# A change to a kernel

A Trainium2 kernel in Tile. Each change is traced through the code before it is run; then its result is given, and at the end why.

## The inputs

From the reference program:

~~~python
D_MODEL = 1024
BATCH = 1
SEQ = 256
DEPTH = 2
CTX_LEN = 256
GRID_W = 64
M_WIDTH = D_MODEL // 2
M_HEAD_DIM = 128
M_HEADS = M_WIDTH // M_HEAD_DIM
N_WIDTH = D_MODEL - M_WIDTH
N_HEAD_DIM = 64
N_HEADS = N_WIDTH // N_HEAD_DIM
MIX_WIDTH = M_WIDTH + N_WIDTH
G_COLS = 4 * M_HEADS
Q_COLS = 2 * M_WIDTH + N_WIDTH
KV_COLS = 2 * M_WIDTH + G_COLS + 2 * N_WIDTH
N_IN = Q_COLS + KV_COLS
CONV_WIDTH = 3
CHUNK = 128
WIN_H = 8
WIN_W = 16
ROPE_AXIS_DIM = M_HEAD_DIM // 2
ROPE_BASE = 10000.0
N_EXPERTS = 16
N_GROUPS = 4
EXPERTS_PER_GROUP = N_EXPERTS // N_GROUPS
TOP_K = 2
MOE_D_FF = 512
NORM_EPS = 1e-6
F_BIAS_LO = 3.0
F_BIAS_HI = 6.0
kernel_name = "hybrid_mlstm_natten_grouped_moe_dit"
_drawn_inputs = setup_inputs
def setup_inputs(seed: int = 0) -> dict:
    key = jax.random.key(seed)
    ks = jax.random.split(key, 24)
    f32 = jnp.float32
    def nrm(k, shape, s):
        return jax.random.normal(k, shape, f32) * s
    gate_base = jnp.concatenate([jnp.zeros((M_HEADS,), f32), jnp.linspace(F_BIAS_LO, F_BIAS_HI, M_HEADS),
                                 jnp.zeros((M_HEADS,), f32), jnp.linspace(F_BIAS_LO, F_BIAS_HI, M_HEADS)])
    return {
        "x": nrm(ks[0], (BATCH, SEQ, D_MODEL), 1.0),
        "c": nrm(ks[1], (BATCH, D_MODEL), 1.0),
        "ctx": nrm(ks[2], (BATCH, CTX_LEN, D_MODEL), 1.0),
        "c_ctx": nrm(ks[3], (D_MODEL,), 1.0),
        "ada_w": nrm(ks[4], (DEPTH, D_MODEL, 6 * D_MODEL), 0.5 * D_MODEL ** -0.5),
        "ada_b": nrm(ks[5], (DEPTH, 6 * D_MODEL), 0.02),
        "norm1_w": 1.0 + nrm(ks[6], (DEPTH, D_MODEL), 0.02),
        "w_in": nrm(ks[7], (DEPTH, D_MODEL, N_IN), D_MODEL ** -0.5),
        "conv_w": nrm(ks[8], (DEPTH, CONV_WIDTH, 2 * M_WIDTH), CONV_WIDTH ** -0.5),
        "conv_b": nrm(ks[9], (DEPTH, 2 * M_WIDTH), 0.02),
        "gate_b": gate_base[None, :] + nrm(ks[10], (DEPTH, G_COLS), 0.1),
        "mnorm_w": 1.0 + nrm(ks[11], (DEPTH, M_WIDTH), 0.02),
        "rpb": nrm(ks[12], (DEPTH, N_HEADS, 2 * WIN_H - 1, 2 * WIN_W - 1), 0.1),
        "w_out": nrm(ks[13], (DEPTH, MIX_WIDTH, D_MODEL), MIX_WIDTH ** -0.5),
        "norm2_w": 1.0 + nrm(ks[14], (DEPTH, D_MODEL), 0.02),
        "router_w": nrm(ks[15], (D_MODEL, N_EXPERTS), D_MODEL ** -0.5),
        "router_b": nrm(ks[16], (N_EXPERTS,), 0.01),
        "exp_w1": nrm(ks[17], (DEPTH, N_EXPERTS, D_MODEL, MOE_D_FF), D_MODEL ** -0.5),
        "exp_w3": nrm(ks[18], (DEPTH, N_EXPERTS, D_MODEL, MOE_D_FF), D_MODEL ** -0.5),
        "exp_w2": nrm(ks[19], (DEPTH, N_EXPERTS, MOE_D_FF, D_MODEL), MOE_D_FF ** -0.5),
        "final_norm_w": 1.0 + nrm(ks[20], (D_MODEL,), 0.02),
    }
def setup_inputs(seed=0):
    import zlib
    import numpy as np
    out = dict(_drawn_inputs(seed))
    spreads = {}
    factors = {'norm1_w': 8.0, 'conv_b': 44.52, 'mnorm_w': 5.593, 'rpb': 8.0, 'final_norm_w': 8.817}
    for name, (base, spread) in spreads.items():
        noise = np.random.default_rng([zlib.crc32(name.encode()), seed]).standard_normal(out[name].shape)
        drawn = base * np.exp(spread * noise) if base else spread * noise
        out[name] = jnp.asarray(drawn.astype(out[name].dtype))
    for name, factor in factors.items():
        out[name] = (out[name] * factor).astype(out[name].dtype)
    return out
~~~

## The kernel

This version passes the check below. Parts that the changes do not touch are left out, as marked.

~~~python
import itertools
from contextlib import nullcontext
import numpy as np
import concourse.bass as bass
import concourse.tile as tile
from concourse import mybir
from concourse.bass import ds
F32 = mybir.dt.float32
F32R = mybir.dt.float32r
BF = mybir.dt.bfloat16
I32 = mybir.dt.int32
AF = mybir.ActivationFunctionType
# ... lines 13 to 16 left out
P = 128
D = 1024
KT = D // P
SEQ = 256
T = 512
DEPTH = 2
NIN = 3600
HM = 4
NE = 16
# ... lines 26 to 29 left out
T2, T4 = 8, 3
# ... lines 31 to 34 left out
def bcast(ap, shape):
    return ap.to_broadcast(shape)
def weave(main, fill, per):
    due = 0.0
    for i, _ in enumerate(main):
        due += per(i) if callable(per) else per
        while due >= 1:
            due -= 1
            if next(fill, None) is None:
                due = -1e9
    for _ in fill:
# ... lines 46 to 48 left out
        for _ in g:
# ... lines 50 to 58 left out
    for _ in gen:
        pass
class Stream:
# ... lines 62 to 64 left out
    def preload(self, n):
        while n and self.units:
            self.raws.append(self.K.load(self.units.pop(0)))
            n -= 1
    def next(self, ahead=None):
        ahead = self.ahead if ahead is None else ahead
        while len(self.parts) < 1 + ahead and (self.raws or self.units):
            if not self.raws:
                self.preload(1)
            self.parts.append(self.K.split(self.raws[0], 2 * self.q))
            self.q ^= 1
            if not self.q:
                self.raws.pop(0)
        return self.parts.pop(0)
class Kernel:
# ... lines 80 to 84 left out
    def constants(self):
# ... lines 86 to 116 left out
        slots = self.work.tile([P, 512], F32, name="slots_f", tag="t2", bufs=T2)[:, :P]
        nc.gpsimd.iota(slots, pattern=[[1, P]], base=0, channel_multiplier=0,
                       allow_small_or_imprecise_dtypes=True)
        self.slots = p.tile([P, P], F32, name="slots")
        nc.vector.tensor_copy(self.slots, slots)
# ... lines 122 to 134 left out
                                             ap=[[0, P], [1, NE]]))
    def row_bcast(self, name, off, n):
        t = self.a[name].tensor
        return bass.AP(tensor=t, offset=self.a[name].offset + off, ap=[[0, P], [1, n]])
    def load_x(self, g):
        self.nc.sync.dma_start(self.X[:, g], self.a["x" if g > 1 else "ctx"][g % 2 * P:(g % 2 + 1) * P])
    def load(self, src):
        pool = self.raws[self.nraw % len(self.raws)]
        self.nraw += 1
        t = pool.tile([P, 4, 512], F32, name="raw")
        self.nc.sync.dma_start(t, src.rearrange("(k p) n -> p k n", p=P))
        return t
    def split(self, raw, k, n=2):
        pool = self.hilos[self.nhilo % len(self.hilos)]
        self.nhilo += 1
        hi = pool.tile([P, 2, 512], F32R, name="whi")
        lo = pool.tile([P, 2, 512], F32R, name="wlo")
        self.nc.scalar.copy(hi[:, :n], raw[:, k:k + n])
        self.nc.vector.tensor_tensor(lo[:, :n], raw[:, k:k + n], hi[:, :n].bitcast(F32), op=ALU.subtract)
        return hi, lo
    def ps(self, dt=F32):
        return self.psum.tile([P, 512], dt, name="ps")
    def ada_raws(self, l, c):
        w = self.a["ada_w"]
        return [self.load(w[l, h * 512:(h + 1) * 512, c * 512:(c + 1) * 512]) for h in range(2)]
    def ada_bias(self, l, c, n, step):
        src = self.a["ada_b"]
        b = self.work.tile([P, 512], F32, name="abias", bufs=1)
        self.nc.gpsimd.memset(b, 0.0)
        self.nc.sync.dma_start(b[0:2 * n], bass.AP(tensor=src.tensor, offset=src.offset + l * 6 * D + c * 512,
                                                     ap=[[step * 512, n], [0, 2], [1, 512]]))
        return b
    def ada_chunk(self, acc, raws, i, first, last):
        for k in range(KT):
            q = k % 4
            self.nc.tensor.matmul(acc[q * 32:(q + 1) * 32], self.svec[:, k, 30 - 2 * i:62 - 2 * i],
                                  raws[k // 4][:, k % 4, :], start=first and k < 4, stop=last and k >= 4,
                                  tile_position=(0, 32 * q), skip_group_check=True)
    def ada_norm1(self, l, out, raws):
# ... lines 174 to 179 left out
        for half in range(2):
            b = self.ada_bias(l, half, 2, 2)
            acc = self.ps()
            for i in range(2):
                c = 2 * i + half
                self.ada_chunk(acc, raws[c] if c in raws else self.ada_raws(l, c), i, i == 0, i == 1)
                if i == 0:
                    yield True
            part = self.work.tile([P, 512], F32, name="part", tag="t2", bufs=T2)
            nc.vector.tensor_tensor(part, acc, b, op=ALU.add)
            ps = acc
            for j in range(4):
                nc.tensor.matmul(ps[:, 4 * j:4 * j + 4], part[:, j * P:(j + 1) * P], self.selrow[:, 0:4],
# ... lines 193 to 196 left out
            nc.vector.scalar_tensor_tensor(A[:, k:k + 4], p3[:, :, 1], 1.0, bcast(n1[:, k:k + 4, None], [P, 4, 2]),
                                           op0=ALU.add, op1=ALU.mult)
            yield True
    def ada_rows(self, l):
# ... lines 201 to 207 left out
        part = self.work.tile([P, 512], F32, name="part", tag="t2", bufs=T2)
        nc.vector.tensor_tensor(part, acc, b, op=ALU.add)
        ps = acc
        nc.tensor.matmul(ps[:32], self.selrow, part, start=True, stop=True)
        nc.scalar.copy(self.mods[:32], ps[:32])
        nc.vector.tensor_tensor(self.mods[32:64], ps[:32], self.mods[:32].bitcast(F32), op=ALU.subtract)
    def mod_bcast(self, mods, m, half, r):
        j = 2 * (m - 2) + half
        ps = self.ps()
        i = 2 * j + r
        self.nc.tensor.matmul(ps, bcast(self.modselr[:, i:i + 1], [64, P]), mods, start=True, stop=True)
        return ps
    def rstd(self, src, n, width, name):
        nc = self.nc
        ss = self.work.tile([P, 16], F32, name="ss" + name)
        junk = self.work.tile([P, 1024], F32, name="junk", tag="t4", bufs=T4)
        for i in range(n):
            nc.scalar.activation(junk[:, :width], src(i), AF.Square, accum_out=ss[:, i:i + 1])
# ... lines 226 to 233 left out
        for half in range(2):
# ... lines 235 to 305 left out
        w = v8(self.raw.tile([P, 4, 512], F32, name="raw"))
        nc.sync.dma_start(w, self.a["w_gates"][l])
        yield True
        hi = v8(self.hilo.tile([P, 2, 512], F32R, name="whi"))
# ... lines 310 to 312 left out
        ps = self.ps()
# ... lines 314 to 320 left out
    def conv(self, l, accs, dst, ctx, k_side):
        nc, w = self.nc, self.work
        g0 = 0 if ctx else 1
        Y = []
        for i, ps in enumerate(accs):
            j = 4 * k_side + i
            src = ps.rearrange("p (g t) -> p g t", g=2)[:, g0:2]
# ... lines 328 to 352 left out
    def gates(self, l, got):
        nc, w, m = self.nc, self.work, self.mix
        ps = got[0]
        gb = w.tile([64, 2], F32, name="gb")
        nc.gpsimd.dma_start(gb, self.a["gate_cols"][l])
        I = w.tile([P, 512], F32, name="gI", tag="t2", bufs=T2)[:64]
# ... lines 359 to 367 left out
        R = 36
        I, Fr = I[:R], Fr[:R]
# ... lines 370 to 433 left out
    def mlstm_head(self, h, lat_only):
# ... lines 435 to 437 left out
        tiles = (2, 3) if lat_only else (0, 1, 2, 3)
# ... lines 439 to 441 left out
        for d in range(2):
# ... lines 443 to 453 left out
            wt = w.tile([P, 4, 1], F32, name="wtok", bufs=4)
# ... lines 455 to 522 left out
    def attention(self, l, tiles, done):
# ... lines 524 to 526 left out
        def scores(g, h):
# ... lines 528 to 531 left out
            if lat and h % 4 == 0:
                self.B = w.tile([P, 64, 4, 4], F32, name="rpbt", tag="t4", bufs=T4)
                src = self.a["rpb_rows"]
# ... lines 535 to 578 left out
        ps, ts, later = {}, {}, []
# ... lines 580 to 590 left out
    def transposed(self, src, dst_hi, dst_lo, s, full=None):
        nc = self.nc
        n = src.shape[1] // P
        for kg in range(0, n, 4):
            m = min(4, n - kg)
            pt = self.ps()
            for j in range(m):
                nc.tensor.transpose(pt[:, j * P:(j + 1) * P], src[:, (kg + j) * P:(kg + j + 1) * P], self.ident)
            p3 = pt[:, :m * P].rearrange("p (k t) -> p k t", k=m)
            nc.scalar.copy(dst_hi[:, kg:kg + m, s], p3)
            nc.vector.tensor_tensor(dst_lo[:, kg:kg + m, s], p3, dst_hi[:, kg:kg + m, s].bitcast(F32),
                                    op=ALU.subtract)
    def mixer(self, l):
        nc, tc, a = self.nc, self.tc, self.a
        last = l == DEPTH - 1
        tiles = (2, 3) if last else (0, 1, 2, 3)
        tok = slice(256, 512) if last else slice(0, 512)
        mp = lambda n, side=None: tc.tile_pool(name=f"{n}{l}", bufs=1, side=side, reuse_waits="tile")
        with mp("mixA") as m:
# ... lines 610 to 617 left out
            if l == 0:
                got = []
                st = self.win_stream(l, (C_Q, C_MK, C_MV, C_NQ, C_NK, C_NV, C_MO))
                self.front = got, self.proj_gates(l, got), st
            got, pg, st = self.front
            with tc.tile_pool(name=f"rawF{l}", bufs=2, reuse_waits="tile") as rawF, \
                    tc.tile_pool(name=f"hiloF{l}", bufs=1, reuse_waits="tile") as hiloF:
                self.raws = [self.raw, rawF, self.raw, rawF, self.raw]
                self.hilos = [self.hilo, hiloF, self.hilo]
                with tc.issue_after(self.yread.ins) if l else nullcontext():
                    self.mixer_front(l, got, pg, st, tok)
            self.raws, self.hilos = [self.raw], [self.hilo]
            with mp("mixN") as mn:
                self.mixn = mn
                self.winmask = mn.tile([P, 4, 64], F32, name="winmask")
                nc.gpsimd.dma_start(self.winmask, a["k_win"])
# ... lines 634 to 640 left out
                def ev_nq(acc):
                    for i, ps in enumerate(acc):
                        nc.scalar.activation(self.nqT[:, i, tok], ps[:, tok], AF.Copy, scale=0.125)
                def ev_nk(acc):
                    for i, ps in enumerate(acc):
                        nc.vector.tensor_copy(self.nkT[:, i], ps)
# ... lines 647 to 652 stand in the diff
                self.rawB = self.open_right("rawB", l, RAWB)
                self.raws = [self.raw, self.rawB] * 3 + [self.rawB]
                self.nraw = 0
                mt = []
                def head_norm(g):
                    hs = self.hsum[:, g].rearrange("p (h e) -> p h e", h=4)
                    r = self.rstd(lambda i: hs[:, i], 4, 128, "mh")
                    nc.vector.tensor_tensor(hs, hs, bcast(r[:, 0:4, None], [P, 4, P]), op=ALU.mult)
                def ev_mo(g, ps):
                    t = self.work.tile([P, 512], F32, name="mot", tag="t2", bufs=T2)
# ... lines 663 to 665 left out
                def mo():
                    proj = self.proj_tok(st, tiles, ev_mo)
                    next(proj)
# ... lines 669 to 671 left out
                    for _ in proj:
                        yield True
                    mt.extend((m.tile([P, KT, 512], F32R, name="hh"), m.tile([P, KT, 512], F32R, name="hl")))
                    for g in tiles:
                        self.transposed(self.hsum[:, g], mt[0][:, 0:4], mt[1][:, 0:4], slice(g * P, (g + 1) * P))
                        yield True
                def natt_done(g, no):
                    self.dump(f"mix{l}_{g}", no)
                    s = slice(g * P, (g + 1) * P)
                    self.transposed(no, mt[0][:, 4:8], mt[1][:, 4:8], s)
                fill = alternate(self.ada_rows(l), mo())
                self.fill, self.ada_next = iter(()), {}
                if not last:
                    self.fill = self.ada_norm1(l + 1, self.ada_out, self.ada_next)
                    fill = chain(fill, itertools.islice(self.fill, 2))
                weave(self.attention(l, tiles, natt_done), fill,
                      lambda i: 1 if i < 11 else 0.7 if last else 0.5)
            self.moeA = self.open_right("moeA", l, 1)
# ... lines 690 to 694 left out
    def mixer_front(self, l, got, pg, st, tok):
# ... lines 696 to 715 left out
        if l == 0:
# ... lines 717 to 724 left out
            R = {0: self.ada_raws(0, 0)}
# ... lines 726 to 758 left out
        rows = False
        for _ in q:
            rows = rows or next(gates) == "rows"
        for i, _ in enumerate(k):
            if i == 0:
                next(convs[0])
            for _ in range(l + 1):
                rows = rows or next(gates) == "rows"
        while not rows:
            rows = next(gates) == "rows"
        for i, _ in enumerate(v):
# ... lines 770 to 776 left out
    def next_front(self, l):
        got = []
        st = self.win_stream(l, (C_Q, C_MK, C_MV, C_NQ, C_NK, C_NV, C_MO))
        st.preload(1)
        self.front = got, self.proj_gates(l, got), st
    def out_proj(self, l, tiles, mh, ml, pool):
# ... lines 783 to 809 left out
        for k2 in range(4):
            part = st.next()
# ... lines 812 to 819 left out
        parts = [st.next() for _ in range(4)]
# ... lines 821 to 826 left out
        for n, g in enumerate(tiles):
# ... lines 828 to 842 left out
    def open_right(self, name, l, bufs):
        p = self.tc.tile_pool(name=f"{name}{l}", bufs=bufs, side="right", reuse_waits="tile")
        self.right.append(p)
        return p.__enter__()
# ... lines 847 to 852 stand in the diff
        kinds = (0,) if l else (1, 0)
        self.ss2 = m.tile([P, 2, 4], F32, name="ss2")
        self.r2 = m.tile([P, 4], F32, name="rstd2")
        self.logits = m.tile([P, 4, NE], F32, name="logits")
        self.A2 = {r: self.X[:, 0] if l else m.tile([P, D], F32, name=f"A2{r}") for r in kinds}
        self.S2 = {r: self.X[:, 1] if l else m.tile([P, D], F32, name=f"S2{r}") for r in kinds}
        if l:
            self.h2h = m.tile([P, nt, D], F32R, name="h2h")
# ... lines 861 to 867 stand in the diff
            nc.gpsimd.dma_start(self.A2[r], self.row_bcast("norm2_w", l * D, D))
        cols = self.ps()
        for b in range(4):
            nc.tensor.matmul(cols[:, b * 16:b * 16 + 16], self.mods[:, b * P:(b + 1) * P], self.modselr, start=True,
# ... lines 872 to 875 left out
        for half in range(2):
            k = slice(half * 4, half * 4 + 4)
            i = 2 * half
            nc.vector.tensor_copy(S[:, k], c3[:, :, 4 + i:6 + i])
            nc.vector.scalar_tensor_tensor(A[:, k], c3[:, :, 8 + i:10 + i], 1.0, bcast(n2[:, k, None], [P, 4, 2]),
                                           op0=ALU.add, op1=ALU.mult)
        self.rwA = {}
        for r in kinds:
            self.rwA[r] = m.tile([P, KT, 32], F32, name=f"rwA{r}")
            nc.vector.tensor_tensor(self.rwA[r], self.rw, bcast(A[:, :, r:r + 1], [P, KT, 32]), op=ALU.mult)
# ... lines 886 to 891 left out
        for r in range(2):
            nc.tensor.matmul(cols[:, 128 + r * NE:128 + (r + 1) * NE], bcast(part[:, r:r + 1], [P, P]),
# ... lines 894 to 896 left out
    def norm2_mods(self, r):
        nc = self.nc
        for half in range(2):
            s = slice(half * 512, (half + 1) * 512)
            nc.vector.scalar_tensor_tensor(self.A2[r][:, s], self.mod_bcast(self.mods, 4, half, r), 1.0,
                                           self.A2[r][:, s], op0=ALU.add, op1=ALU.mult)
            nc.scalar.copy(self.S2[r][:, s], self.mod_bcast(self.mods, 3, half, r))
    def norm2_logits(self, l, g, square=None):
# ... lines 905 to 907 left out
        for kg in range(2):
# ... lines 909 to 912 left out
            hT.append(w.tile([P, 4, P], F32, name="h2T", tag="t2", bufs=T2))
            self.turned = (nc.scalar.copy if kg else nc.vector.tensor_copy)(hT[kg], pt.rearrange("p (k t) -> p k t", k=4))
# ... lines 915 to 917 left out
        nc.vector.tensor_scalar(q[:, 0:1], self.ss2[:, 0, g:g + 1], 1.0 / D, EPS, op0=ALU.mult, op1=ALU.add)
        nc.vector.scalar_tensor_tensor(q[:, 1:2], self.ss2[:, 1, g:g + 1], 1.0 / D, q[:, 0:1], op0=ALU.mult, op1=ALU.add)
# ... lines 920 to 925 left out
        part = w.tile([P, 512], F32, name="lpart", tag="t2", bufs=T2)[:, :P]
# ... lines 927 to 931 left out
    def norm2_rows(self, l, g):
        nc, w = self.nc, self.work
        r, i = int(g < 2), g - 2 if l else g
        h2 = w.tile([P, D], F32, name="h2", tag="t4", bufs=T4)
        for half in range(2):
            s = slice(half * 512, (half + 1) * 512)
            nc.vector.scalar_tensor_tensor(h2[:, s], self.X[:, g, s], self.r2[:, g:g + 1], self.A2[r][:, s], op0=ALU.mult,
                                           op1=ALU.mult)
            (nc.vector if half else nc.gpsimd).tensor_tensor(h2[:, s], h2[:, s], self.S2[r][:, s], op=ALU.add)
        if l:
            nc.scalar.copy(self.h2h[:, i], h2)
            nc.vector.tensor_tensor(self.h2l[:, i], h2, self.h2h[:, i].bitcast(F32), op=ALU.subtract)
        else:
            nc.sync.dma_start(self.hd[i * P:(i + 1) * P], h2)
    def weights(self, l):
        w13 = lambda e, h: [self.a[n][l, e, h * 512:(h + 1) * 512, :] for n in ("exp_w1", "exp_w3")] if e < NE else []
        yield from w13(0, 0)
        yield from w13(0, 1)
        for e in range(NE):
            yield from w13(e + 1, 0)
            for h in range(2):
                yield self.a["exp_w2"][l, e, :, h * 512:(h + 1) * 512]
            yield from w13(e + 1, 1)
    def prefetch(self, n):
        while len(self.loaded) < n:
            u = next(self.units, None)
            if u is None:
                break
            self.loaded.append(self.load(u))
    def take(self, n):
        self.prefetch(n)
        u, self.loaded = self.loaded[:n], self.loaded[n:]
        return u
    def moe(self, l):
        nc, tc, a = self.nc, self.tc, self.a
        tiles = (2, 3) if l else (0, 1, 2, 3)
        nt = len(tiles)
        with tc.tile_pool(name=f"moe{l}", bufs=1, reuse_waits="tile") as m, \
                tc.tile_pool(name=f"moe2{l}", bufs=2, reuse_waits="tile") as m2, \
                tc.tile_pool(name=f"raw{l}", bufs=RAW2, reuse_waits="tile") as raw2, \
                tc.tile_pool(name=f"hilo{l}", bufs=HILO2, reuse_waits="tile") as hilo2:
            self.m, self.m2 = m, m2
            self.raws = [self.rawB] * RAWB + [self.raw] * RAW + [raw2] * RAW2
            self.hilos = [self.hilo] * 2 + [hilo2] * HILO2
            self.nraw = self.nhilo = 0
            self.units, self.loaded = self.weights(l), []
            self.prefetch(len(self.raws))
            with tc.issue_after(self.scored.ins):
                next(self.fill, None)
            R = self.route(l, self.logits[:, :nt], nt)
            self.mb5, self.side = {}, []
            def mod5():
                for r in ((0,) if l else (1, 0)):
                    self.mb5[r] = self.X[:, 0] if l else self.moeA.tile([P, D], F32, name="S20" if r else "S21")
                    for half in range(2):
                        nc.scalar.copy(self.mb5[r][:, half * 512:(half + 1) * 512],
                                       self.mod_bcast(self.mods, 5, half, r))
            if l:
                self.experts_groups(l, nt, R, mod5)
                self.final()
                self.overflow_groups(l, nt, R)
# ... lines 993 to 1012 stand in the diff
    def route(self, l, lg, nt):
        nc, m, w = self.nc, self.m, self.work
        V = nc.vector
        sh = [P, nt, NE]
        t = lambda name, shape=sh: m.tile(shape, F32, name=name)
        col = lambda ap, n=NE: bcast(ap[:, :, None], [P, nt, n])
        mx, sm = t("r_mx", [P, nt]), t("r_sm", [P, nt])
        sc, sel = t("r_sc"), t("r_sel")
        V.tensor_reduce(mx, lg, axis=AX.X, op=ALU.max)
        V.tensor_tensor(sc, lg, col(mx), op=ALU.subtract)
        nc.scalar.activation(sc, sc, AF.Exp)
        V.tensor_reduce(sm, sc, axis=AX.X, op=ALU.add)
        V.reciprocal(sm, sm)
        V.tensor_tensor(sc, sc, col(sm), op=ALU.mult)
        V.tensor_tensor(sel, sc, bcast(self.rb[:, None, :], sh), op=ALU.add)
# ... lines 1028 to 1033 left out
        V.tensor_reduce(gs.rearrange("p t g -> p (t g)"), pr, axis=AX.X, op=ALU.max)
        V.tensor_reduce(mx, gs, axis=AX.X, op=ALU.max)
        V.tensor_tensor(key[:, :, :4], gs, col(mx, 4), op=ALU.is_equal)
        V.tensor_tensor(key[:, :, :4], key[:, :, :4], bcast(self.rank16[:, None, 0:4], [P, nt, 4]), op=ALU.mult)
        V.tensor_reduce(k1, key[:, :, :4], axis=AX.X, op=ALU.max)
        V.tensor_tensor(gs, key[:, :, :4], col(k1, 4), op=ALU.is_equal)
        sm4, low = t("r_sm4"), t("r_low", [P, nt, 4])
        o, b4 = sm4.rearrange("p t (g e) -> p (t g) e", g=4), [P, nt * 4, 4]
        V.tensor_scalar(low, gs, 1.0, -NEG, op0=ALU.subtract, op1=ALU.mult)
        V.tensor_tensor(o, s4, bcast(gs.rearrange("p t g -> p (t g)")[:, :, None], b4), op=ALU.mult)
        V.tensor_tensor(o, o, bcast(low.rearrange("p t g -> p (t g)")[:, :, None], b4), op=ALU.add)
        O = t("r_o", [P, 2, nt, NE])
        for c in range(2):
            V.tensor_reduce(mx, sm4, axis=AX.X, op=ALU.max)
            V.tensor_tensor(key, sm4, col(mx), op=ALU.is_equal)
            V.tensor_tensor(key, key, bcast(self.rank16[:, None, :], sh), op=ALU.mult)
            V.tensor_reduce(k1, key, axis=AX.X, op=ALU.max)
# ... lines 1051 to 1059 left out
        both, wt = t("r_both", [P, 2, nt * NE]), t("r_wt", [P, 2, nt])
# ... lines 1061 to 1075 left out
        slot = t("r_slot", [P, 2, nt])
# ... lines 1077 to 1088 left out
        return dict(slot=slot, val=val, cnt=cnt)
# ... lines 1090 to 1104 left out
    def route_groups(self, nt, gs, O, wt, key, pp):
# ... lines 1106 to 1111 left out
        V.tensor_reduce(cm, pp[:, 128:132], axis=AX.X, op=ALU.max)
# ... lines 1113 to 1115 left out
        for i in range(2):
            V.tensor_tensor(key, O[:, i], bcast(wt[:, i, :, None], [P, nt, NE]), op=ALU.mult)
# ... lines 1118 to 1122 left out
    def dispatch(self, nt, R, rnd, tag):
        nc, m = self.nc, self.m
        pd = self.ps()
        n = 0
        for c in range(2):
            slot = R["slot"][:, c]
            if rnd:
                less = m.tile([P, nt], F32, name="less")
                nc.vector.tensor_scalar(less, slot, float(rnd * P), None, op0=ALU.subtract)
                slot = less
            oh = self.work.tile([P, nt, P], F32R, name="oh", tag="t2", bufs=T2)
            nc.vector.tensor_tensor(oh, bcast(self.slots[:, None, :], [P, nt, P]), bcast(slot[:, :, None], [P, nt, P]),
                                    op=ALU.is_equal)
            for i in range(nt):
                mm = nc.tensor.matmul(pd[:, :4 * NE], oh[:, i], R["val"][:, i, c].rearrange("p f e -> p (f e)"),
                                      start=n == 0, stop=n == 2 * nt - 1)
                n += 1
        self.routed_mm = mm
        d = m.tile([P, 4, NE], F32, name="disp" + tag)
        nc.vector.tensor_copy(d, pd[:, :4 * NE].rearrange("p (f e) -> p f e", f=4))
        z = m.tile([P, 2, NE], F32, name="dispz" + tag)
        nc.vector.tensor_scalar(z, d[:, 0:2], 0.0, float(BIG), op0=ALU.is_equal, op1=ALU.mult)
        idx = m.tile([P, 2, NE], I32, name="idx" + tag)
# ... lines 1146 to 1152 stand in the diff
                                          bounds_check=ntok - 1, oob_is_err=False)
    def scatter(self, yd, idx, ntok, src):
        s = self.nc.gpsimd.indirect_dma_start(out=yd, out_offset=bass.IndirectOffsetOnAxis(ap=idx, axis=0),
                                              in_=src, in_offset=None, bounds_check=2 * ntok - 1, oob_is_err=False)
        return s
    def expert_in(self, x, acc):
# ... lines 1159 to 1161 left out
        for h in range(2):
            w13 = self.take(2)
            for q in range(2):
                for i, ps in enumerate(acc):
# ... lines 1166 to 1173 left out
    def expert_act(self, acc, gate):
        nc, m2 = self.nc, self.m2
        s = self.work.tile([P, FF], F32, name="s1", tag="t2", bufs=T2)
# ... lines 1177 to 1180 left out
        self.transposed(s, ah, al, slice(0, P))
        return ah, al
    def expert_out(self, aT, py, start, stop):
# ... lines 1184 to 1186 left out
        for half in range(2):
            for k2 in range(2):
                hi, lo = self.split(w2[half], k2 * 2)
                for kk in range(2):
                    k = k2 * 2 + kk
                    nc.tensor.matmul(py[half], ah[:, k], hi[:, kk], start=start and k == 0, stop=False)
                    nc.tensor.matmul(py[half], al[:, k], hi[:, kk], start=False, stop=False)
                    nc.tensor.matmul(py[half], ah[:, k], lo[:, kk], start=False, stop=stop and k == 3)
                self.aside()
    def aside(self):
        if self.side and next(self.side[0], None) is None:
            self.side.pop(0)
    def pipeline(self, x_of, gate_of, done, per):
        gens, accs = {}, {}
        def begin(e):
            accs[e] = []
            gens[e] = self.expert_in(x_of(e), accs[e])
            next(gens[e])
        begin(0)
        run(gens[0])
        for e in range(NE):
# ... lines 1208 to 1210 left out
            if e % per == 0:
                py = [self.ps(), self.ps()]
            self.expert_out(aT, py, e % per == 0, e % per == per - 1)
            if e + 1 < NE:
                run(gens[e + 1])
            if e % per == per - 1:
                done(e, py)
# ... lines 1218 to 1224 stand in the diff
        scats = []
# ... lines 1226 to 1233 stand in the diff
            xl = m2.tile([P, KT, P], F32R, name="xl")
            self.transposed(XG[e % 3], xh, xl, slice(0, P))
            return xh, xl
# ... lines 1237 to 1242 stand in the diff
            sc = self.scatter(yd, idx[:, 1, e:e + 1], ntok, y)
# ... lines 1244 to 1250 stand in the diff
        G = {}
        def group(g):
            oh = m2.tile([P, nt, P], F32R, name="goh")
            for i in range(nt):
                self.routed = nc.vector.tensor_scalar(oh[:, i], self.slots, R["sg"][:, i, g:g + 1], None,
                                                      op0=ALU.is_equal)
# ... lines 1257 to 1259 left out
            for kg in range(2):
                for src, dst in ((self.h2h, xh), (self.h2l, xl)):
                    ps = self.ps()
                    for j in range(4):
                        k = kg * 4 + j
                        for i in range(nt):
                            nc.tensor.matmul(ps[:, j * P:(j + 1) * P], src[:, i, k * P:(k + 1) * P], oh[:, i],
                                             start=i == 0, stop=i == nt - 1, skip_group_check=True)
                    p3 = ps.rearrange("p (k t) -> p k t", k=4)
                    (nc.scalar.copy if dst is xh else nc.vector.tensor_copy)(dst[:, kg * 4:kg * 4 + 4], p3)
# ... lines 1270 to 1278 left out
            oht = m2.tile([P, nt, P], F32R, name="goht")
            nc.scalar.copy(oht, ps[:, :nt * P].rearrange("p (i t) -> p i t", i=nt))
            G[g] = (xh, xl), gate, oht
        def combine(g, py):
            oht = G[g][2]
            yh = self.work.tile([P, D], F32R, name="gyh", tag="t4", bufs=T4)
            yl = self.work.tile([P, D], F32R, name="gyl", tag="t4", bufs=T4)
            for half in range(2):
                s = slice(half * 512, (half + 1) * 512)
                t = self.work.tile([P, 512], F32, name="y5", tag="t2", bufs=T2)
                nc.vector.tensor_tensor(t, py[half], self.mb5[0][:, s], op=ALU.mult)
                nc.scalar.copy(yh[:, s], t)
                nc.vector.tensor_tensor(yl[:, s], t, yh[:, s].bitcast(F32), op=ALU.subtract)
                if half == 0:
                    yield True
            for half in range(2):
                s = slice(half * 512, (half + 1) * 512)
                for i in range(nt):
                    yield True
                    ps = self.ps()
                    nc.tensor.matmul(ps, oht[:, i], yh[:, s], start=True, stop=False)
                    nc.tensor.matmul(ps, oht[:, i], yl[:, s], start=False, stop=True)
                    nc.vector.tensor_tensor(self.X[:, i + 2, s], self.X[:, i + 2, s], ps, op=ALU.add)
# ... lines 1302 to 1321 left out
        t = self.work.tile([P, 512], F32, name="y5", tag="t2", bufs=T2)
        nc.vector.tensor_tensor(t, y, self.mb5[int(g < 2)][:, s], op=ALU.mult)
        nc.vector.tensor_tensor(self.X[:, g, s], self.X[:, g, s], t, op=ALU.add)
    def overflow_expert(self, l, e, src, idx, ntok, gate):
# ... lines 1326 to 1328 left out
        self.gather(src, idx, ntok, xg)
        xT = self.work.tile([P, KT, P], F32, name="oxT", tag="t4", bufs=T4)
# ... lines 1331 to 1337 left out
        for n in ("exp_w1", "exp_w3"):
            ps = self.ps()
            for k in range(KT):
                wt = self.work.tile([P, 512], F32, name="ow", tag="t2", bufs=T2)
                nc.sync.dma_start(wt, a[n][l, ds(e, 1), k * P:(k + 1) * P, :].rearrange("o p f -> (o p) f"))
                nc.tensor.matmul(ps, xT[:, k], wt, start=k == 0, stop=k == KT - 1)
            hps.append(ps)
        s = self.work.tile([P, FF], F32, name="os", tag="t2", bufs=T2)
# ... lines 1346 to 1350 left out
        aT = self.work.tile([P, 4, P], F32, name="oaT", tag="t2", bufs=T2)
        nc.vector.tensor_copy(aT, pt.rearrange("p (k t) -> p k t", k=4))
        y = self.work.tile([P, D], F32, name="oy", tag="t4", bufs=T4)
        for half in range(2):
            ps = self.ps()
            for k in range(4):
                wt = self.work.tile([P, 512], F32, name="ow", tag="t2", bufs=T2)
                nc.sync.dma_start(wt, a["exp_w2"][l, ds(e, 1), k * P:(k + 1) * P,
                                                  half * 512:(half + 1) * 512].rearrange("o p f -> (o p) f"))
                nc.tensor.matmul(ps, aT[:, k], wt, start=k == 0, stop=k == 3)
            nc.scalar.copy(y[:, half * 512:(half + 1) * 512], ps)
        return y
    def overflow(self, l, nt, R, hd, yd):
        nc, tc, m = self.nc, self.tc, self.m
        ntok = nt * P
# ... lines 1366 to 1372 stand in the diff
                tab = self.dram.tile([NE, P, 3], F32, name="otab")
                nc.sync.dma_start(tab.rearrange("e p f -> p e f"), f)
                with tc.For_i(0, NE) as e:
                    c = m.tile([P, 3], F32, name="oc")
                    nc.sync.dma_start(c, tab[ds(e, 1)].rearrange("o p f -> (o p) f"))
                    ci = m.tile([P, 2], I32, name="oci")
                    nc.vector.tensor_copy(ci, c[:, 0:2])
                    y = self.overflow_expert(l, e, hd, ci[:, 0:1], ntok, c[:, 2:3])
                    self.scatter(yd, ci[:, 1:2], ntok, y)
    def overflow_groups(self, l, nt, R):
# ... lines 1383 to 1385 left out
        with tc.If(v > P):
            hd = self.dram.tile([ntok, D], F32, name="ghd")
            yd = self.dram.tile([4 * ntok, D], F32, name="gyd")
            for i in range(nt):
                h2 = self.work.tile([P, D], F32, name="oh2", tag="t4", bufs=T4)
                nc.vector.tensor_tensor(h2, self.h2h[:, i].bitcast(F32), self.h2l[:, i].bitcast(F32), op=ALU.add)
                nc.sync.dma_start(hd[i * P:(i + 1) * P], h2)
            z = self.work.tile([P, D], F32, name="oz", tag="t4", bufs=T4)
            nc.vector.memset(z, 0.0)
            for i in range(4 * nt):
                nc.sync.dma_start(yd[i * P:(i + 1) * P], z)
            slot = m.tile([P, nt], F32, name="g_slot")
            nc.vector.tensor_reduce(slot, R["sg"], axis=AX.X, op=ALU.max)
            val = m.tile([P, nt, 4 + NE], F32, name="g_val")
            nc.vector.tensor_tensor(val[:, :, 0:4], R["gs"], bcast(self.tokp[:, :nt, None], [P, nt, 4]), op=ALU.mult)
            nc.vector.tensor_copy(val[:, :, 4:], R["gate"])
            for rnd in range(1, nt):
                pd = self.ps()
                for i in range(nt):
                    oh = m2.tile([P, P], F32, name="ooh")
                    nc.vector.tensor_scalar(oh, self.slots, float(rnd * P), slot[:, i:i + 1], op0=ALU.add,
                                            op1=ALU.is_equal)
# ... lines 1408 to 1446 left out
    def build(self):
        nc, tc, a = self.nc, self.tc, self.a
        with tc.tile_pool(name="pers", bufs=1) as self.pers, \
                tc.tile_pool(name="raw", bufs=RAW) as self.raw, \
                tc.tile_pool(name="hilo", bufs=2) as self.hilo, \
                tc.tile_pool(name="work", bufs=2) as self.work, \
                tc.tile_pool(name="psum", bufs=8, space=PSUM) as self.psum, \
                tc.tile_pool(name="dram", bufs=1, space=DRAM) as self.dram:
            self.raws, self.hilos = [self.raw], [self.hilo]
            self.nraw = self.nhilo = 0
            self.X = self.pers.tile([P, 4, D], F32, name="X")
# ... lines 1458 to 1538 left out
~~~

## The check

Each version is built for the chip and then run in the instruction-level simulator with its race detector on. The run must end, and the outputs must be finite and agree with the reference within bounds. A version can fail by a data race, a semaphore race, a deadlock, NaN or inf, wrong values, a read of memory that it has not written, or a refusal by the build. The simulator fills memory that was never written with NaN and refuses most reads of bytes that still belong to an earlier tile. Tile gives a tile its slot at its first write; tiles of one tag take their slots in the order in which the code first writes them, while other ready work may be reordered; a deadlock over slots is found when the kernel is built.

## Change 1, to the kernel above

~~~diff
--- before.py
+++ after.py
@@ -647,6 +647,8 @@
                 fill = chain(self.proj_T(st, tok, ev_nq), self.proj_T(st, slice(0, 512), ev_nk),
                              self.proj_tok(st, range(4), lambda g, ps: nc.scalar.copy(self.nv[:, g], ps)))
                 st.ahead = 0
+                if not last:
+                    self.zero_rows()
                 weave(chain(*[self.mlstm_head(h, last) for h in range(4)]), fill, 12 / 20)
                 self.dump(f"qT{l}", self.qT); self.dump(f"kT{l}", self.kT); self.dump(f"hsum{l}", self.hsum)
                 mbp.__exit__(None, None, None)
@@ -847,6 +849,13 @@
     def close_right(self):
         while self.right:
             self.right.pop().__exit__(None, None, None)
+    def zero_rows(self):
+        nc = self.nc
+        self.yd = self.dram.tile([2 * T, D], F32, name="yd")
+        z = self.work.tile([P, 512], F32, name="oz", tag="t2", bufs=T2)
+        nc.gpsimd.memset(z, 0.0)
+        for i in range(0, 2 * T, P):
+            nc.sync.dma_start(self.yd[i:i + P].rearrange("p (c n) -> p c n", c=2), bcast(z[:, None, :], [P, 2, 512]))
     def norm2_cols(self, l, tiles):
         nc, m = self.nc, self.moeA
         nt = len(tiles)
@@ -861,7 +870,6 @@
             self.h2l = m.tile([P, nt, D], F32R, name="h2l")
         else:
             self.hd = self.dram.tile([nt * P, D], F32, name="hd")
-            self.yd = self.dram.tile([2 * nt * P, D], F32, name="yd")
         n2 = m.tile([P, KT], F32, name="n2w")
         nc.sync.dma_start(n2, self.a["norm2_cols"][l])
         for r in kinds:
@@ -993,20 +1001,9 @@
             else:
                 self.experts(l, nt, R, self.hd, self.yd, mod5)
                 self.raws = [self.raw]
-                self.next_front(l + 1)
-                self.overflow(l, nt, R, self.hd, self.yd)
-                for i, g in ((2, 2), (3, 3), (0, 0), (1, 1)):
-                    y = self.rawB.tile([P, 4, 512], F32, name="raw").rearrange("p (c h) n -> p c (h n)", c=2)
-                    self.yread = nc.sync.dma_start(y, self.yd.rearrange("(c i p) d -> i p c d", c=2, p=P)[i])
-                    for half in range(2):
-                        s = slice(half * 512, (half + 1) * 512)
-                        (nc.gpsimd if half else nc.vector).tensor_tensor(y[:, 0, s], y[:, 0, s], y[:, 1, s], op=ALU.add)
-                        nc.vector.tensor_tensor(y[:, 0, s], y[:, 0, s], self.mb5[int(g < 2)][:, s], op=ALU.mult)
-                        nc.vector.tensor_tensor(self.X[:, g, s], self.X[:, g, s], y[:, 0, s], op=ALU.add)
-                    if i == 3:
-                        with tc.issue_after(self.yread.ins):
-                            self.front[2].preload(1)
                 with tc.issue_after(self.yread.ins):
+                    self.next_front(l + 1)
+                    self.front[2].preload(1)
                     next(self.front[1])
             self.raws, self.hilos = [self.raw], [self.hilo]
         self.close_right()
@@ -1146,7 +1143,7 @@
         self.routed = nc.vector.scalar_tensor_tensor(idx, d[:, 0:2], -1.0, z, op0=ALU.add, op1=ALU.add)
         wt = m.tile([P, NE], F32, name="dispw" + tag)
         nc.vector.tensor_tensor(wt, d[:, 2], d[:, 3], op=ALU.add)
-        return wt, idx
+        return wt, idx, d[:, 0]
     def gather(self, hd, idx, ntok, dst):
         return self.nc.gpsimd.indirect_dma_start(out=dst, out_offset=None, in_=hd,
                                           in_offset=bass.IndirectOffsetOnAxis(ap=idx, axis=0),
@@ -1218,7 +1215,7 @@
     def experts(self, l, nt, R, hd, yd, mod5):
         nc, tc, m, m2 = self.nc, self.tc, self.m, self.m2
         ntok = nt * P
-        d, idx = self.dispatch(nt, R, 0, "")
+        d, idx, tok1 = self.dispatch(nt, R, 0, "")
         XG = [self.moeA.tile([P, D], F32, name=n) for n in ("A20", "S20", "A21")]
         for x in XG:
             nc.gpsimd.memset(x, 0.0)
@@ -1226,8 +1223,12 @@
         gat = lambda e: self.gather(hd, idx[:, 0, e:e + 1], ntok, XG[e % 3]) if e < NE else None
         gat(0)
         gat(1)
-        with tc.issue_after(self.routed_mm.ins), tc.issue_after(self.routed.ins):
+        held = self.routed, self.turned, self.routed_mm
+        self.overflow(l, nt, R, hd, yd)
+        with tc.issue_after(held[0].ins), tc.issue_after(held[2].ins):
             run(self.fill)
+        oht = m.tile([P, nt, P], F32R, name="oht")
+        Y = {}
         def x_of(e):
             gat(e + 2)
             xh = m2.tile([P, KT, P], F32R, name="xh")
@@ -1237,6 +1238,11 @@
         def done(e, py):
             if e == NE - 3:
                 mod5()
+                for i in range(nt):
+                    nc.vector.tensor_scalar(oht[:, i], self.slots, float(1 + i * P), tok1[:, NE - 1:NE], op0=ALU.add,
+                                            op1=ALU.is_equal)
+            if e == NE - 1:
+                return combine(py)
             y = self.work.tile([P, D], F32, name="y", tag="t4", bufs=T4)
             for half in range(2):
                 nc.scalar.copy(y[:, half * 512:(half + 1) * 512], py[half])
@@ -1244,7 +1250,56 @@
             for o in scats:
                 self.tc.declare_no_dep(sc.ins, o.ins, reason="other rows")
             scats.append(sc)
-        with self.tc.issue_after(self.routed.ins), self.tc.issue_after(self.turned.ins):
+            if e == NE - 2:
+                self.prefetch(2)
+                for g in (2, 3):
+                    read(g)
+                for g in (2, 3):
+                    for half in range(2):
+                        s = slice(half * 512, (half + 1) * 512)
+                        y = Y[g][:, 0, s]
+                        (nc.gpsimd if half else nc.vector).tensor_tensor(y, y, Y[g][:, 1, s], op=ALU.add)
+                        nc.vector.tensor_tensor(y, y, self.mb5[0][:, s], op=ALU.mult)
+                        nc.vector.tensor_tensor(self.X[:, g, s], self.X[:, g, s], y, op=ALU.add)
+                for g in (0, 1):
+                    read(g)
+                    for half in range(2):
+                        s = slice(half * 512, (half + 1) * 512)
+                        y = Y[g][:, 0, s]
+                        nc.gpsimd.tensor_tensor(y, y, Y[g][:, 1, s], op=ALU.add)
+        def read(g):
+            Y[g] = self.rawB.tile([P, 4, 512], F32, name="raw").rearrange("p (c h) n -> p c (h n)", c=2)
+            self.yread = nc.sync.dma_start(Y[g], yd.rearrange("(c i p) d -> i p c d", c=2, p=P)[g])
+        def combine(py):
+            yh = self.work.tile([P, D], F32R, name="yh", tag="t4", bufs=T4)
+            yl = self.work.tile([P, D], F32R, name="yl", tag="t4", bufs=T4)
+            def rows(g, s):
+                ps = self.ps()
+                nc.tensor.matmul(ps, oht[:, g], yh[:, s], start=True, stop=False)
+                nc.tensor.matmul(ps, oht[:, g], yl[:, s], start=False, stop=True)
+                return ps
+            for half in range(2):
+                s = slice(half * 512, (half + 1) * 512)
+                t = self.work.tile([P, 512], F32, name="y5", tag="t2", bufs=T2)
+                nc.vector.tensor_tensor(t, py[half], self.mb5[0][:, s], op=ALU.mult)
+                nc.scalar.copy(yh[:, s], t)
+                nc.vector.tensor_tensor(yl[:, s], t, yh[:, s].bitcast(F32), op=ALU.subtract)
+                for g in (2, 3):
+                    nc.vector.tensor_tensor(self.X[:, g, s], self.X[:, g, s], rows(g, s), op=ALU.add)
+            yh = self.work.tile([P, D], F32R, name="yh", tag="t4", bufs=T4)
+            yl = self.moeA.tile([P, D], F32R, name="A20")
+            for half in range(2):
+                s = slice(half * 512, (half + 1) * 512)
+                nc.scalar.copy(yh[:, s], py[half])
+                nc.vector.tensor_tensor(yl[:, s], py[half], yh[:, s].bitcast(F32), op=ALU.subtract)
+            for g in (0, 1):
+                for half in range(2):
+                    s = slice(half * 512, (half + 1) * 512)
+                    y = Y[g][:, 0, s]
+                    nc.vector.tensor_tensor(y, y, rows(g, s), op=ALU.add)
+                    (nc.vector if half else nc.gpsimd).tensor_tensor(y, y, self.mb5[1][:, s], op=ALU.mult)
+                    (nc.vector if half else nc.gpsimd).tensor_tensor(self.X[:, g, s], self.X[:, g, s], y, op=ALU.add)
+        with tc.issue_after(held[0].ins), tc.issue_after(held[1].ins):
             self.pipeline(x_of, lambda e: d[:, e:e + 1], done, 1)
     def experts_groups(self, l, nt, R, mod5):
         nc, m, m2 = self.nc, self.m, self.m2
@@ -1366,7 +1421,7 @@
         v = nc.values_load(R["cnt"][0:1, 0:1], min_val=0, max_val=ntok)
         with tc.If(v > P):
             for rnd in range(1, nt):
-                d, idx = self.dispatch(nt, R, rnd, "o")
+                d, idx, _ = self.dispatch(nt, R, rnd, "o")
                 f = m.tile([P, NE, 3], F32, name="of")
                 nc.vector.tensor_copy(f[:, :, 0:2], idx.rearrange("p f e -> p e f"))
                 nc.vector.tensor_copy(f[:, :, 2], d)
~~~

### Trace

1. The hunks, in order.
- mixer: for `not last` (layer 0), `self.zero_rows()` runs before the mLSTM weave.
- zero_rows: DRAM `yd` of [1024, 1024]; `z` [P,512] under tag t2 (8 slots); memset on gpsimd; 8 sync DMAs.
- norm2_cols: drops its own `yd`.
- moe: the overflow call, the four `yd` reads and the X adds leave; `next_front`, `preload(1)` and `next(self.front[1])` sit behind `yread`.
- dispatch returns a third value, `d[:, 0]`.
- experts: `held` saved; overflow placed before `run(self.fill)`; new `oht` in `m` (2 KiB per partition).
- done: one-hots at e=13, reads and adds at e=14, `combine` at e=15, which replaces the last scatter. New t4 tiles `yh`, `yl`, and `A20` from moeA.
- overflow unpacks three values.

2. Is `yd` the same tensor as before? The old size was 2*nt*P = 1024 rows in layer 0; the new one is 2*T = 1024. Layer 1 takes the `if l:` branch and has its own `gyd`, so `yd` is created once and every name resolves.

3. zero_rows. i = 0, 128, ..., 896 gives 8 DMAs of 128 rows. The destination is `p (c n) -> p c n`, c=2, n=512; the source is `z[:, None, :]` broadcast to [P,2,512]. The step of 0 is on the source, and the Trainium skill says a DMA source may repeat. Both sides are F32, so the sync queue has no cast. Rows 0..1023 are all covered.

4. Does every row that is read hold a value? Each token has two (choice, token) rows. Experts 0..14 scatter theirs, overflow scatters rounds 1..3, and expert 15's first-round rows now keep the zeros. Their contribution comes from `combine`, so nothing is missed or counted twice. Overflow rows and first-round rows are disjoint slots, so running overflow first changes no sum.

5. Are the scatters ordered behind the zeros? Tile records the write-after-write from the zero DMAs to the first scatter. The removed edges are only `declare_no_dep(sc.ins, o.ins)` among first-round scatters. Later scatters are issued from the same gpsimd program after the first one, whose wait for the zeros came before. The overflow scatter precedes them likewise.

6. Reads at e=14. `scats.append(sc)` has run for expert 14, so 15 scatters are traced before `read(2)`. The previous code read after 16 scatters with the same removed edges; the new read conflicts with each of the 15 and is traced after them. Expert 15 writes nothing to `yd`, so there is no later writer.

7. One-hot values. `idx = d - 1 + z` with z=BIG where d is 0, so `tok1` holds token+1 and 0 for an empty slot. `oht[p,i,t] = (t + 1 + i*128 == tok1[p])`. For i=0 the left side runs 1..128, for i=3 it runs 385..512, and an empty slot matches nothing. A pointer scalar `tok1[:, 15:16]` is [P,1] F32 and the immediate sits beside it as in `ooh`; `self.slots` is 0..127. F32R output matches `goh`.

8. combine arithmetic. The matmul contracts over 128 slots: `oht[:, g].T @ yh[:, s]` gives [128 tokens, 512] in one 2 KiB bank. hi plus lo restores the value. For g=2,3, py is multiplied by `mb5[0]` before the matmul and added to X. For g=0,1 raw py goes through, is added to Y, then multiplied by `mb5[1]`. The old factors were `mb5[int(g < 2)]`: the same. The gate is already inside, since the old `y` was a plain copy of py.

9. Engines. gpsimd ops touch Y, mb5 and X, all SBUF. The PSUM readers are vector and scalar, each vector op with one PSUM input. py[0], py[1] plus rotating `rows` banks fit in 8, and the py readers wait for nothing that needs their banks.

10. moeA reuse. XG[0]=A20 serves experts 0,3,...,15; `x_of(15)` is traced before expert 15's output, so `combine`'s new `A20` follows its last read. `mod5` at e=13 takes S20, last used for expert 13 (13 % 3 = 1), and S21. Both `mod5` tiles are before the adds at e=14.

11. t4 has 3 slots: in `combine`, yh, yl, second yh. Any of them can wait for expert 14's `y`, released by its scatter, which depends on nothing in `combine`. No cycle.

12. rawB slots. Could the reads starve expert 15's w2? At done(14), units w13(15,*) have been taken and only the two w2 units remain; `self.prefetch(2)` traces their loads before `read(2)`. Y[2] and Y[3] are consumed in done(14), so even if w2 sits in rawB, Y[0] and Y[1] get slots from Y[2], Y[3] or the w2 splits. Expert 15's output does not need Y[0] or Y[1]. That closes the cycle question for this pool.

13. Overflow moved ahead of `run(self.fill)`. Its dispatch overwrites `self.routed` and `self.routed_mm` with instructions inside the If; `held` keeps the outer ones, and both later `issue_after` calls in `experts` use `held`. PSUM: the half-finished fill may hold one `acc`; overflow uses a few banks of the other seven. Its work tiles rotate within t2 and t4.

14. Could a load before the If need a slot freed only after it? `self.prefetch(len(self.raws))` claims every raw slot before the If, and chunk 3 of `ada_norm1` is multiplied in `run(self.fill)` after it. If chunk 3's raws were already loaded, or if `next(self.fill)` loads chunk 1 after the prefetch, a slot crosses the If. Where `ada_next` is filled is left out, and whether outside loads may pass the If as a unit is not shown. This stays open, possible but not established.

15. Removed block. Its waits were the reads behind the last scatter and behind overflow; both are regenerated from the accesses. `next_front` and two more raw tiles use `self.raw` in the same count as before, behind `yread`, which is now read(1). `self.front` is set before layer 1's mixer.

16. Space: `oht` adds 2 KiB to `moe0`; the total cannot be formed.

17. Weighing. Values, ranges and lifetimes close. The remaining doubts are slots across the If (deadlock) and 2 KiB of space (refusal). The riskiest new access is the `yd` read at e=14, closed by the full zeroing in `zero_rows` and by expert 15 no longer scattering. The forecast is that the version passes.

Verdict before the run: it passes the check (chance of passing: 69 in 100).

### Result

The version deadlocked.

~~~text
DeadlockException: Deadlock detected!
Tile abias_8149 (needed by I-8150, InstMemset from kernel.py::163) is waiting for a slot of tag 'abias' (without tag= or offset=, a tile's tag is its name) of pool 'work' (bufs=1); all of that tag's slots are held by abias_3234.
Tile raw_4321 (needed by I-4322, InstDMACopy from kernel.py::145) is waiting for a slot of tag 'raw' (without tag= or offset=, a tile's tag is its name) of pool 'raw0' (bufs=2); all of that tag's slots are held by raw_3230, raw_3232.
Tile whi_3914 (needed by I-3916, InstTensorCopy from kernel.py::152) is waiting for a slot of tag 'whi' (without tag= or offset=, a tile's tag is its name) of pool 'hilo' (bufs=2); all of that tag's slots are held by whi_3884, whi_3894.
Tile ps_3378 (needed by I-3377, BassTileConditionalBlock from kernel.py::1422) is waiting for a slot of tag 'ps' (without tag= or offset=, a tile's tag is its name) of pool 'psum' (bufs=8); only 1 of that tag's slots is held (by ps_3237), but this control-flow block can't start until as many are free as its body uses.
Tile raw_4208 (needed by I-4209, InstDMACopy from kernel.py::145) is waiting for a slot of tag 'raw' (without tag= or offset=, a tile's tag is its name) of pool 'raw' (bufs=3); all of that tag's slots are held by raw_3224, raw_3226, raw_3228.
Tile raw_4148 (needed by I-4149, InstDMACopy from kernel.py::145) is waiting for a slot of tag 'raw' (without tag= or offset=, a tile's tag is its name) of pool 'rawB0' (bufs=4); all of that tag's slots are held by raw_3218, raw_3220, raw_3222, raw_4079.
Tile whi_3934 (needed by I-3936, InstTensorCopy from kernel.py::152) is waiting for a slot of tag 'whi' (without tag= or offset=, a tile's tag is its name) of pool 'hilo0' (bufs=1); all of that tag's slots are held by whi_3904.
If the tiles on a line above must be live at the same time, raise bufs= for their tag or give some of them another tag.
  line 1590, in kernel: with tile.TileContext(nc, schedule_with_timeline_sim=True) as tc:
~~~

## Trying a fix

The `ps` line says that the conditional block at line 1422, overflow's `If`, waits while only `ps_3237` is held, so its body needs all eight banks. That tile follows `abias_3234`: both belong to the half of `ada_norm1` that `next(self.fill, None)` in `moe` left at its first `yield True`. The bank is freed only after the later `part`, a tile of tag t2, and the small matmuls, all traced in `run(self.fill)`. Change 1 put `self.overflow(...)` before that call, so `part` also queues behind the t2 tiles of the block, while the block waits for the bank. The `abias`, `raw` and `whi` lines are the backlog. Step 13 wrongly let the block run on seven banks. A repair has to close the accumulator before the block; finishing the fill first does so and keeps overflow ahead of the experts.

~~~diff
--- before.py
+++ after.py
@@ -1225,7 +1225,7 @@
         gat(1)
         held = self.routed, self.turned, self.routed_mm
-        self.overflow(l, nt, R, hd, yd)
         with tc.issue_after(held[0].ins), tc.issue_after(held[2].ins):
             run(self.fill)
+        self.overflow(l, nt, R, hd, yd)
         oht = m.tile([P, nt, P], F32R, name="oht")
         Y = {}
~~~

The fill now ends before the `If`, freeing `ps_3237` and `abias_3234`; the block finds eight banks and the pipeline opens its own afterwards. A new load in the fill could need a raw slot, but the first refill after the prefetch, `raw_4079`, comes after the pipeline's `whi_3884`, so the fill likely loads nothing there. Hidden behind this fault may lie the slot order of the `yd` reads in `rawB`, or the 2 KiB of `oht`. Passing is the likelier outcome. Chance of passing: 77 in 100.

The patched version passed the check.

The pass confirms that finishing the fill ahead of the block removes the deadlock, and that neither `oht` nor the `yd` reads in `rawB` hid another fault; the patched version was not run on a chip. The patch cures the fault for the check and keeps overflow ahead of the experts. It gives up only the place of `run(self.fill)` behind the block. The words "A repair has to close the accumulator before the block" were too strict: not opening it until after the block would also leave its bank free. That the fill loads nothing into the raw pools stays a likelihood.

## Why change 1 failed

The deciding rule is in the message: a control-flow block "can't start until as many are free as its body uses". The notes on Tile agree: an `If` is scheduled as a discrete unit. Three unrolled rounds, each with `pd`, two `hps` tiles and two output tiles, already ask for more than eight. Before the change, `run(self.fill)` came first and overflow followed the whole pipeline, so no accumulator was open across the block.

On a chip. The build stops while the instructions are being ordered, so no program exists and nothing reaches a chip.

The trace in hindsight. Step 13 went wrong: "the half-finished fill may hold one `acc`; overflow uses a few banks of the other seven." It found the held tile, then treated the conditional like straight code, whose tiles can rotate through seven slots, and never counted the body's `self.ps()` calls. It also passed over `part`, which shares t2 with the body's tiles.

Step 14 asked the right kind of question, a slot crossing the If, but asked it only of raw loads and left it open; the tile that blocks the If is in PSUM. Step 17 kept "slots across the If" as a doubt and still forecast a pass. The patched version settles that doubt by order alone, with no slot added.

To carry over. When a Tile conditional block is moved ahead of the rest of a suspended generator, list every tile the generator holds at its yield and count the slots that the block's body uses per tag, at most all of the tag's. If those and the slots held across the block by tiles that the body does not use are together more than the tag has, and the held tiles are released only by code traced after the block that cannot run before it, the build deadlocks.
